# A change to a kernel

A Trainium2 kernel in raw Bass. Each change is traced through the code before it is run; then its result is given, and at the end why.

## The inputs

From the reference program:

~~~python
D_MODEL = 1024
BATCH = 1
SEQ = 128
DEPTH = 2
DEC_BATCH = 1
DEC_SEQ = 512
PAST_LEN = 128
GRID_W = 64
N_MIXERS = 2
N_MLA_LAYERS = (DEPTH + 1) // 2
N_NAT_LAYERS = DEPTH // 2
MLA_HEADS = 16
MLA_NOPE_DIM = 64
MLA_ROPE_DIM = 32
MLA_V_DIM = 64
MLA_Q_LORA = 384
MLA_KV_LORA = 256
MLA_IN_DIM = MLA_Q_LORA + MLA_KV_LORA + MLA_ROPE_DIM
MLA_SCALE = (MLA_NOPE_DIM + MLA_ROPE_DIM) ** -0.5
ROPE_THETA = 10000.0
NAT_HEADS = 16
NAT_HEAD_DIM = D_MODEL // NAT_HEADS
NAT_SCALE = NAT_HEAD_DIM ** -0.5
WIN_H = 8
WIN_W = 16
Q_COLS = WIN_W
K_COLS = 2 * WIN_W
N_COL_BLOCKS = GRID_W // Q_COLS
N_EXPERTS = 16
N_GROUPS = 4
EXPERTS_PER_GROUP = N_EXPERTS // N_GROUPS
TOPK_GROUPS = 1
TOP_K = 2
D_EXPERT = 256
Q_BLOCK = 128
NORM_EPS = 1e-6
NEG_INF = -1e30
kernel_name = 'hybrid_mla_natten_grouped_moe_diffusion_step'
~~~

The reference program's inputs, by name, type and shape:

~~~text
x_prompt: float32 [1, 128, 1024]
x_sample: float32 [1, 512, 1024]
cache_mla_ckv: float32 [1, 1, 128, 256]
cache_mla_krope: float32 [1, 1, 128, 32]
cache_nat_k: float32 [1, 1, 128, 16, 64]
cache_nat_v: float32 [1, 1, 128, 16, 64]
c: float32 [1, 1024]
c_ctx: float32 [1024]
w_ada: float32 [2, 1024, 6144]
b_ada: float32 [2, 6144]
norm_mix: float32 [2, 1024]
norm_ffn: float32 [2, 1024]
norm_final: float32 [1024]
mla_w_in: float32 [1, 1024, 672]
mla_q_norm: float32 [1, 384]
mla_w_uq: float32 [1, 384, 1536]
mla_kv_norm: float32 [1, 256]
mla_w_ukv: float32 [1, 256, 2048]
mla_w_o: float32 [1, 1024, 1024]
nat_w_qkv: float32 [1, 1024, 3072]
nat_rpb: float32 [1, 16, 15, 31]
nat_w_o: float32 [1, 1024, 1024]
w_router: float32 [1024, 16]
router_bias: float32 [16]
moe_w_gate: float32 [2, 16, 1024, 256]
moe_w_up: float32 [2, 16, 1024, 256]
moe_w_down: float32 [2, 16, 256, 1024]
~~~

## The kernel

This version passes the check below. Parts that the changes do not touch are left out, as marked.

~~~python
from contextlib import ExitStack
import numpy as np
import concourse.bass as bass
from concourse import mybir
F32 = mybir.dt.float32
I32 = mybir.dt.int32
U32 = mybir.dt.uint32
ALU = mybir.AluOpType
ACT = mybir.ActivationFunctionType
AXX = mybir.AxisListType.X
P = 128
D = 1024
KD = D // P
NT = 5
CTX = 4
TOK = NT * P
DEPTH = 2
# ... lines 18 to 23 left out
MLA_SCALE = float(QD) ** -0.5
# ... lines 25 to 35 left out
MAXT = E + XTILES
TILES = MAXT + 2
STAT = E - 1
# ... lines 39 to 53 left out
K_IOTA, K_LT, K_STEP, K_BASE, K_FIRST = 0, 128, 384, 388, 404
NK = 420
def constants():
# ... lines 57 to 83 left out
    k[:, K_IOTA:K_IOTA + P] = np.arange(1, P + 1)
# ... lines 85 to 89 left out
def build(nc, a, o):
    with ExitStack() as ctx:
        def sem(name):
            return ctx.enter_context(nc.semaphore(name))
# ... lines 94 to 99 left out
        R = sb("rows", 6 * D)
        BIG = sb("big", 20480)
# ... lines 102 to 109 left out
        rti = sb("slot_of", 6 * NT, P, U32)
# ... lines 111 to 118 left out
        def x_(t):
            return X[:, t * D:(t + 1) * D]
# ... lines 121 to 126 left out
        def big(off, n, k=None):
            assert off + n <= 20480
            v = BIG[:, off:off + n]
            return v if k is None else v.rearrange("p (k n) -> p k n", k=k)
        def bank(b, n=512, at=0):
            return PS[:, b * 512 + at:b * 512 + at + n]
# ... lines 133 to 165 left out
        yb = [big(13568 + i * D, D) for i in range(2)]
        grow = big(512, D)
        last_tok = big(1536, 15)
        moved_tok = big(1552, 13)
        last = big(1568, 26).rearrange("p (x n) -> p x n", x=2)
        moved = big(1600, 22).rearrange("p (x n) -> p x n", x=2)
        first_tok = big(1632, 1)
        tok_at, gate_at = info[:, 0:STAT], info[:, STAT:2 * STAT]
        place = big(9344, 2 * NT * P).rearrange("p (q n) -> p q n", n=P)
        in_tile = big(10624, 2 * NT * TILES).rearrange("p (q n) -> p q n", n=TILES)
        paid = big(10896, 4 * NT * TILES).rearrange("p (q x n) -> p q x n", x=2, n=TILES)
        vecs = big(7000, P)
        vecb = big(7128, P)
        lgT = [big(7040 + i * P, P) for i in range(2)]
        toep = BIG[0:H, 12416:12416 + 2 * ROWS * TOEP * ROWS].rearrange("h (v r d a) -> h v r d a", v=2, r=ROWS, a=ROWS)
# ... lines 181 to 186 stand in the diff
        pay2 = big(1920, NT)
        upto_M = [rt[:, MZ:MZ + E]] + [big(6400 + t * E, E) for t in range(NT - 1)]
        GU = [big(2304, 4096), big(15616, 4096), W[:, 0:4096], W[:, 4096:8192], HT[:, 0:4096]]
        DN = [W[:, 8192:10240], W[:, 10240:12288], R[:, 0:2048], R[:, 2048:4096]]
        gfin = HT[:, 4096:4096 + D]
        modD = nc.dram_tensor("modrows", [DEPTH, 2, 6 * D], F32).ap()
        toepD = nc.dram_tensor("toeplitz", [H, 2 * ROWS, TLEN], F32).ap()
        hD, xD = ([nc.dram_tensor(f"{n}rows{l}", [TOK + P, D], F32).ap() for l in range(DEPTH)] for n in "hx")
        s_const, s_x, s_vec, s_par, s_ck = (sem(n) for n in ("const_in", "x_in", "vec_in", "gains_and_router_in", "mlacache_in"))
        s_yz, s_toep, s_toepd, s_rows = (sem(n) for n in (
            "scratch_zeroed", "toep_built", "toep_stored", "bias_rows_and_rpb_in"))
        s_vt, s_vc, s_cond, s_sg = (sem(n) for n in ("vec_transposed", "vec_copied", "cond_ready", "cond_sigmoid"))
        s_dve, s_pool, s_act = sem("dve_chain"), sem("pool_chain"), sem("act_chain")
        NORMS = ("m0", "f0", "m1", "f1", "fin")
        n_sd, n_rs, n_ha, n_hd, n_tr, n_ta, n_td = (sem(f"norm_{n}") for n in (
            "sqrt", "rstd", "scaled", "h_dve", "transposed", "hT_act", "hT_dve"))
        n_st = sem("norm_stored")
# ... lines 204 to 214 left out
        x_rdy = sem("x_ready")
        r_ab = sem("rows_in")
        r_g = sem("gates_in")
        m_mm, m_b, m_cp, m_st, m_tr, m_md = (sem(f"ada_{n}") for n in ("products", "bias_in", "rows", "stored", "transposed", "columns"))
        w_in = [sem(f"w_in{i}") for i in range(5)]
        w_half = sem("w_in3_second_half")
        w_used = [sem(f"w_used{i}") for i in range(3)] + [None] * 2
        g_mm, g_ea, g_ed = (sem(f"products_{x}") for x in ("done", "taken_act", "taken_dve"))
# ... lines 223 to 225 left out
        l_sd, l_rs, l_n, l_tr, l_ta, l_td, l_rope, l_qr, k_rc = (sem(n) for n in (
            "lat_sqrt", "lat_rstd", "lat_normed", "lat_transposed", "lat_T_act", "lat_T_dve",
            "k_rope_ready", "q_rope_ready", "krope_copied"))
        a_s, a_mx, a_ex, a_ri, a_pt, a_pa, a_pd, a_pv, a_oc, a_o = (sem(f"att_{n}") for n in (
            "scores", "max", "exp", "rinv", "pT", "pT_act", "pT_dve", "pv", "oT_raw", "oT"))
        k_mm, k_ea, k_ed, q_mm, q_ea = (sem(n) for n in ("kT_done", "kT_act", "kT_dve", "qT_done", "qT_act"))
# ... lines 232 to 237 left out
        b_in = [sem(f"bias_in{i}") for i in range(4)]
        b_ok = sem("bias_masked")
        qk_mm, qk_ea, qk_ed = sem("qkT_done"), sem("qkT_act"), sem("qkT_dve")
        kc_in, kc_tr, kc_ta, kc_td = sem("natcache_in"), sem("kc_ko_transposed"), sem("kcT_kout_act"), sem("kcT_kout_dve")
        ko_out = sem("kout_stored")
        vs_in = sem("v_shifted")
        rr_lt, rr_lc, rr_lg, rr_sg, rr_m, rr_cnt, rr_tot, rr_tab, rr_hot, rr_info = (sem(n) for n in (
            "logitsT_parts", "logitsT_copied", "logits", "scores", "choice", "ranks", "choices_summed", "tile_table", "first_slots", "first_info"))
        u_in = [sem(f"expert_gateup_in{i}") for i in range(5)]
        d_in = [sem(f"expert_down_in{i}") for i in range(4)]
        DNS = (4, 4, 3, 3)
        e_gw, e_dw, e_gi, e_ys = ([[sem(f"moe{l}_{n}{i}") for i in range(2)] for l in range(DEPTH)] for n in (
            "gateup_in", "down_in", "rows_in", "y_stored"))
        e_tab, e_next = ([sem(f"moe{l}_{n}") for l in range(DEPTH)] for n in ("tables_ready", "last_tiles_moved"))
        c_in = [sem(f"x_back{t}") for t in range(NT)]
        (e_tr, e_ta, e_td, e_gu, e_sg, e_ga, e_ac, e_at, e_ae, e_dn, e_gr, e_yd) = (
            [sem(f"moe{l}_{n}") for l in range(DEPTH)] for n in (
# ... lines 255 to 260 stand in the diff
                 + [("ada", 0, j) for j in range(4, 12)] + [("wo0", 0, 0), ("wo0", 0, 1)] + [("ada", 1, j) for j in range(4)],
                 [("ada", 1, 4), ("qkv", 0, 4), ("qkv", 0, 5), ("ada", 1, 5), ("ada", 1, 6), ("ada", 1, 7)] + [("qkv", 0, 2), ("qkv", 0, 3)]
                 + [("ada", 1, 8), ("ada", 1, 9), ("qkv", 0, 0), ("ada", 1, 10), ("ada", 1, 11), ("qkv", 0, 1), ("wo1", 0, 0), ("wo1", 0, 1)]]
        SLOTS_ = [[0, 1, 2, 3, 0, 1, 2, 0, 2] + [0, 1] * 4 + [0, 1] + [2] * 4,
                  [4, 1, 2, 0, 0, 0, 1, 2, 0, 0, 1, 0, 0, 2, 0, 2]]
        def in_columns(i):
            return i % 12 < 4
        def col_rank(i):
            return i if i < 4 else i - 8
        def row_rank(i):
            return i - 4 if i < 12 else i - 8
        def ada_bank(i):
# ... lines 273 to 293 left out
        def _(sp):
# ... lines 295 to 324 left out
            for l in range(DEPTH):
# ... lines 326 to 348 left out
                sp.wait_ge(e_gi[l][1], 16)
# ... lines 350 to 353 left out
                sp.wait_ge(e_gi[l][0], 16)
# ... lines 355 to 371 left out
                trips = sp.value_load(rtx[0:1, 31:32], min_val=1, max_val=5)
                with sp.Fori(0, trips) as i:
                    free = sp.value_load(rtx[0:1, bass.ds(i + MAXT, 1)], min_val=11, max_val=21)
                    for j in range(2):
                        dn = sp.value_load(rtx[0:1, bass.ds(i * 2 + (STAT - 1 + j), 1)], min_val=0, max_val=E - 1)
                        gu = sp.value_load(rtx[0:1, bass.ds(i * 2 + (STAT + j), 1)], min_val=0, max_val=E - 1)
                        sp.wait_ge(e_dn[l], free + j)
                        sp.dma_start(DN[2 + j], a["down"][l][bass.ds(dn, 1)]).then_inc(e_dw[l][j], 16)
                        sp.wait_ge(e_gu[l], free + (j + 1))
                        sp.dma_start(GU[j], a["gu"][l][bass.ds(gu, 1)]).then_inc(e_gw[l][j], 16)
                sp.wait_ge(e_dn[l], trips * 2 + (STAT - 2))
                last = sp.value_load(rtx[0:1, bass.ds(trips * 2 + (STAT - 1), 1)], min_val=0, max_val=E - 1)
                sp.dma_start(DN[2], a["down"][l][bass.ds(last, 1)]).then_inc(e_dw[l][0], 16)
                if l == 0:
                    static_load(1, 1)
                    sp.wait_ge(c_in[2], 16)
                    for n in range(2, len(LOADS[1])):
# ... lines 389 to 395 stand in the diff
            sp.wait_ge(ko_out, 16)
        @block.gpsimd
        def _(pool):
            chain = [0]
            def link(ins):
                chain[0] += 1
                ins.then_inc(s_pool, 1)
                pool.wait_ge(s_pool, chain[0])
            def spread(dst, l, cond, m, sm):
                pool.dma_start(dst, bass.AP(modD.tensor, ((l * 2 + cond) * 48 + m) * P, [[0, P], [1, D]])).then_inc(sm, 16)
            def rows_in(s, l, m):
                for c in range(2):
# ... lines 408 to 431 left out
            for v, (d0, d1) in enumerate(((0, 31), (7, 23))):
                for r in range(ROWS):
                    ins = pool.tensor_scalar(toep[:, v, r, TOEP - 16 - d1:TOEP - 16 - d0, :], rpbr[:, 31 - d1:31 - d0, 7 - r:15 - r], -1.0, None, ALU.mult)
# ... lines 435 to 450 left out
            def rotate(src, dst, t, nh):
# ... lines 452 to 455 left out
                link(pool.tensor_tensor(tm[0], x1, cs, ALU.mult))
                link(pool.tensor_tensor(tm[1], x2, sn, ALU.mult))
                link(pool.tensor_tensor(tm[2], x1, sn, ALU.mult))
                link(pool.tensor_tensor(tm[3], x2, cs, ALU.mult))
                link(pool.tensor_tensor(dst[:, :, :, 0, :], tm[0], tm[1], ALU.subtract))
                return pool.tensor_tensor(dst[:, :, :, 1, :], tm[2], tm[3], ALU.add)
# ... lines 462 to 464 left out
                link(rotate(halves(lat[:, t, QL + KVL:IN_DIM], 1), halves(krw[:, t, :], 1), t, 1))
            pool.tensor_copy(krw[:, 5, :], lat[:, CTX, QL + KVL:IN_DIM]).then_inc(l_rope, 1)
            pool.wait_ge(l_n, 10)
            pool.dma_start(o["ckv"], lat[:, CTX, QL:QL + KVL]).then_inc(s_out, 16)
            pool.wait_ge(s_out, 32)
            pool.nop().then_inc(l_qr, 1)
            pool.wait_ge(g_ea, AT_EA["uq"] + 10)
            pool.wait_ge(g_ed, AT_ED["uq"] + 10)
            for t in range(4):
                v = q[:, t, :].rearrange("p (h n) -> p h n", h=H)[:, :, NOPE:QD].rearrange("p h (x f i) -> p h x f i", x=2, f=2)
                link(rotate(v, v, t, H))
            pool.nop().then_inc(l_qr, 1)
# ... lines 477 to 483 stand in the diff
                    pool.memset(biasb[i][:, :, 0:P], 0.0).then_inc(b_ok, 1)
                def bias_masks(h):
                    pool.wait_ge(b_in[h % 4], 48 * (h // 4 + 1) + 16)
                    for n, v in enumerate((0, 2)):
                        mask = const[:, C_MASK + n * LOCAL:C_MASK + (n + 1) * LOCAL]
                        b = biasb[h % 4][:, v, P:]
                        pool.tensor_tensor(b, b, mask, ALU.add).then_inc(b_ok, 1)
                for i in range(16, 24):
                    mod_rows(i)
                pool.wait_ge(kc_ta, 2)
                pool.wait_ge(kc_td, 2)
# ... lines 495 to 507 left out
            for l in range(DEPTH):
# ... lines 509 to 515 left out
                pool.dma_start(rk, a["const"][:, NCONST:]).then_inc(r_ab, 16)
                pool.wait_ge(x_rdy, hrow(s, NT))
                gates_in(s, l, 40)
                def rows_of(token, par):
                    pool.indirect_dma_start(gat[par], None, hD[l], bass.IndirectOffsetOnAxis(
                        ap=token.bitcast(U32), axis=0)).then_inc(e_gi[l][par], 16)
# ... lines 522 to 527 left out
                def add_rows(token, par):
                    pool.indirect_dma_start(xD[l], bass.IndirectOffsetOnAxis(ap=token.bitcast(U32), axis=0),
                                            yb[par], None, compute_op=ALU.add).then_inc(e_ys[l][par], 16)
                def last_token(n):
                    return last_tok[:, n:n + 1]
                def add_static(n):
                    pool.wait_ge(e_yd[l], n + 1)
                    if n:
                        pool.wait_ge(e_ys[l][(n - 1) % 2], 16 * ((n - 1) // 2 + 1))
                    add_rows(tok_at[:, n:n + 1], n % 2)
                for n in range(3, STAT + 2):
# ... lines 539 to 541 left out
                    rows_of(tok_at[:, n:n + 1] if n < STAT else last_token(n - STAT + 3), n % 2)
# ... lines 543 to 549 left out
                trips = pool.value_load(rtx[0:1, 31:32], min_val=1, max_val=5)
                with pool.Fori(0, trips) as i:
                    for par in range(2):
                        pool.wait_ge(e_gi[l][par], i * 16 + 16 * 8)
                        pool.wait_ge(e_ys[l][par], i * 16 + 16 * 7)
                    pool.nop().then_inc(e_gate, 1)
                    pool.tensor_copy(moved_tok, last_tok[:, 2:15]).then_inc(e_next[l], 1)
                    pool.wait_ge(e_next[l], i * 2 + 1)
                    pool.nop().then_inc(e_gate, 1)
                    pool.tensor_copy(last_tok[:, 0:13], moved_tok).then_inc(e_next[l], 1)
                    pool.wait_ge(e_next[l], i * 2 + 2)
                    pool.nop().then_inc(e_gate, 1)
                    for j in range(2):
                        pool.wait_ge(e_yd[l], i * 2 + (STAT + j))
                        pool.wait_ge(e_ys[l][1 - j], i * 16 + (112, 128)[j])
                        pool.nop().then_inc(e_gate, 1)
                        add_rows(last_token(j), j)
# ... lines 567 to 576 stand in the diff
                if w_used[w_slot(what, l, j)[0]] is not None:
                    pe.nop().then_inc(w_used[w_slot(what, l, j)[0]], 1)
            def transpose(dst, src, n=P):
                return pe.transpose(dst, src, const[0:n, C_ID:C_ID + n])
            def ada(l, j):
                i = l * 12 + (FRONT.index(j) if l * 12 + j < 4 else j)
                if i >= 2:
                    pe.wait_ge(m_cp, i if 4 <= i <= 16 else i - 1)
                if 13 <= i < 16:
                    pe.wait_ge(m_md, col_rank(i))
                slot = w_wait(pe, "ada", l, j)
                w = w_(slot, KD, 512)
# ... lines 589 to 673 left out
            def gemm_unit(name, u, n, ks, lhs, rhs, done=None):
# ... lines 675 to 918 left out
            def moe(l):
                trips = None
                def rows_T(par, gi):
                    pe.wait_ge(e_gi[l][par], gi)
# ... lines 923 to 933 left out
                def acts_T(ready):
                    pe.wait_ge(e_ac[l], ready)
# ... lines 936 to 938 left out
                def down(b, w_in_, w_ready, tiles, free, out=1):
                    pe.wait_ge(w_in_, w_ready)
                    pe.wait_ge(e_ae[l], tiles)
                    if free is not None:
                        pe.wait_ge(e_yd[l], free)
# ... lines 944 to 957 left out
                    acts_T(n + 1)
                pe.wait_ge(rr_tab, l + 1)
                trips = pe.value_load(rtx[0:1, 31:32], min_val=1, max_val=5)
                with pe.Fori(0, trips) as i:
                    rows_T(1, i * 16 + 16 * 8)
                    for j in range(2):
                        gateup(j, e_gw[l][j], i * 16 + 16, i * 2 + (STAT + 1 + j))
                        if j == 0:
                            rows_T(j, i * 16 + 16 * 8)
                        down(2 + j, e_dw[l][j], i * 16 + 16, i * 2 + (STAT + j), i * 2 + (STAT - 1 + j))
                        acts_T(i * 2 + (STAT + 1 + j))
                down(2, e_dw[l][0], trips * 16 + 16, trips * 2 + STAT, None, 3)
# ... lines 970 to 983 stand in the diff
                    wv.append(w_(w_wait(pe, "qkv", 0, 5), KD, 512))
                pe.wait_ge(n_ta, hcol("m1", t + 1))
                pe.wait_ge(n_td, hcol("m1", t + 1))
                v_unit(u)
                if u < 3:
                    x_transposes("m1", u + 2)
                if u in (5, 7, 9):
                    ada(1, 5 + (5, 7, 9).index(u))
                if u >= 8:
                    pe.wait_ge(g_mm, AT_MM["vproj"] + u + 1)
                    release("qkv", 0, u - 4)
            pe.wait_ge(kc_in, 32)
# ... lines 996 to 1071 left out
            pe.wait_ge(kc_ta, 2)
            pe.wait_ge(kc_td, 2)
            pe.wait_ge(g_ea, AT_EA["vproj"] + 5)
            pe.wait_ge(g_ed, AT_ED["vproj"] + 5)
            for w in range(NW + 3):
                if w < NW:
                    nat_scores(w)
                if w == 3:
                    pe.wait_ge(vs_in, 192)
                if 2 <= w < NW + 2:
                    nat_pT(w - 2)
                if w >= 3:
# ... lines 1084 to 1089 stand in the diff
            def link(ins):
                chain[0] += 1
                ins.then_inc(s_act, 1)
                act.wait_ge(s_act, chain[0])
            def rms(s, t):
                i = NORMS.index(s)
                ss, sd = (st[:, n + 5 * i:n + 5 * i + 5] for n in (0, 25))
                link(act.activation((HM if s == "m1" else HB)[t], x_(t), ACT.Square, accum_out=ss[:, t:t + 1]))
                act.activation(sd[:, t:t + 1], ss[:, t:t + 1], ACT.Sqrt, scale=1.0 / D, bias=const[:, C_EPS:C_EPS + 1]).then_inc(n_sd, 1)
            def warm(func):
                act.activation(st[:, 140:141], const[:, C_EPS:C_EPS + 1], func)
            def f_stage(l):
# ... lines 1102 to 1117 left out
                for t in range(NT):
# ... lines 1119 to 1127 left out
                    act.wait_ge(x_rdy, hrow(s, t + 1))
                    act.dma_start(xD[l][t * P:(t + 1) * P, :], x_(t)).then_inc(n_st, 16)
                    rms(s, t)
                    if 1 <= t < NT - 1:
                        scores(t - 1)
                        warm(ACT.Sqrt)
                warm(ACT.Sigmoid)
                store(NT - 1)
                columns(NT - 1)
                columns_2(NT - 1)
                parts(NT - 1)
                scores(NT - 1)
# ... lines 1140 to 1146 stand in the diff
                        act.wait_ge(n_ha, plain("fin", v + 1))
                        act.dma_start(o["y"][v * P:(v + 1) * P, :], HB[v]).then_inc(n_st, 16)
                act.wait_ge(n_st, stored("fin"))
            for t in range(NT):
                act.dma_start(x_(t), a["x"][t * P:(t + 1) * P, :]).then_inc(b_in[t] if t < 4 else s_x, 16)
            act.wait_ge(s_vc, 1)
            act.activation(st[:, 144:160], vecT[:, 0:16], ACT.Sigmoid).then_inc(s_sg, 1)
            act.wait_ge(s_const, 16)
            for t in range(NT + 1):
                if t < NT:
                    act.wait_ge(b_in[t] if t < 4 else s_x, 16)
                    rms("m0", t)
# ... lines 1159 to 1271 left out
            def moe(l):
                def rows_T(ready, b=3):
                    act.wait_ge(e_tr[l], ready)
                    act.activation(gatT[:, 0:4, :], bank(b).rearrange("p (c n) -> p c n", c=4), ACT.Copy).then_inc(e_ta[l], 1)
                def sigmoid(ready, free):
                    act.wait_ge(e_gu[l], ready)
                    if free is not None:
                        act.wait_ge(e_ga[l], free)
                    act.activation(sig, bank(0, DE), ACT.Sigmoid).then_inc(e_sg[l], 1)
                act.wait_ge(n_st, stored(f"f{l}"))
                rows_T(1, 4)
                for n in range(STAT):
                    sigmoid(n + 1, n or None)
                    if n < STAT - 1:
                        rows_T(n + 2)
                act.wait_ge(rr_tab, l + 1)
                trips = act.value_load(rtx[0:1, 31:32], min_val=1, max_val=5)
                with act.Fori(0, trips) as i:
                    rows_T(i * 2 + (STAT + 1))
                    for j in range(2):
                        sigmoid(i * 2 + (STAT + 1 + j), i * 2 + (STAT + j))
# ... lines 1293 to 1299 stand in the diff
                for t in range(NT):
                    act.dma_start(x_(t), xD[l][t * P:(t + 1) * P, :]).then_inc(c_in[t], 16)
            f_stage(0)
            moe(0)
            def v_out(u):
                act.wait_ge(g_mm, AT_MM["vproj"] + u + 1)
                t, j = WIN[u]
# ... lines 1307 to 1313 stand in the diff
                    act.wait_ge(n_tr, upto("m1", v + 1))
                    for k in range(4):
                        ins = act.activation(hT[:, k, v * P:(v + 1) * P], bank(2 * (v % 2), P, k * P), ACT.Identity,
                                             scale=mod[:, 1, v // CTX, k:k + 1], bias=mod[:, 0, v // CTX, k:k + 1])
                    ins.then_inc(n_ta, 1)
                if t == 3:
                    v_out(0)
            for u in (2, 4, 6, 8):
                v_out(u)
            act.wait_ge(kc_tr, 1)
            act.activation(kcT[:, 0:4, :], bank(0).rearrange("p (c n) -> p c n", c=4), ACT.Copy).then_inc(kc_ta, 1)
            for n in range(0, 16, 2):
# ... lines 1326 to 1352 left out
        def _(dve):
            chain = [0]
            def link(ins):
                chain[0] += 1
                ins.then_inc(s_dve, 1)
                dve.wait_ge(s_dve, chain[0])
            def tt(dst, x, y, op):
                return dve.tensor_tensor(dst, x, y, op)
            def rstd(s, t):
                i = NORMS.index(s)
                sd, rs = (st[:, n + 5 * i:n + 5 * i + 5] for n in (25, 50))
                dve.wait_ge(n_sd, upto(s, t + 1))
                dve.reciprocal(rs[:, t:t + 1], sd[:, t:t + 1]).then_inc(n_rs, 1)
# ... lines 1366 to 1372 stand in the diff
                    dve.wait_ge(n_rs, upto("fin", t + 1))
                    dve.scalar_tensor_tensor(out=HB[t], in0=x_(t), scalar=rs[:, t:t + 1], in1=gfin, op0=ALU.mult, op1=ALU.mult).then_inc(n_ha, 1)
            def mod_copy(i):
                dve.wait_ge(m_mm, i + 1)
                if col_rank(i) >= 1 and i != 12:
                    dve.wait_ge(m_tr, col_rank(i))
                if i == 12:
                    dve.wait_ge(m_st, 32 * 8)
                dve.tensor_copy(modrow[:, :], PS[:, ada_out_at(i):ada_out_at(i) + P]).then_inc(m_cp, 1)
            def mod_columns(i):
                l, j = divmod(i, 12)
                j = FRONT[j] if l == 0 else j
# ... lines 1385 to 1389 left out
                ins = tt(dst, src, vecT[:, at + 4 * j:at + 4 * j + 4].unsqueeze(1).to_broadcast([P, 2, 4]), ALU.add)
                if j >= 2:
                    link(ins)
                    gain = vecT[:, at + 16 + k0:at + 20 + k0].unsqueeze(1).to_broadcast([P, 2, 4])
                    ins = dve.scalar_tensor_tensor(out=dst, in0=dst, scalar=1.0, in1=gain, op0=ALU.add, op1=ALU.mult)
                ins.then_inc(m_md, 1)
            def ada_rows(i):
# ... lines 1397 to 1402 left out
                ins = tt(modrow[:, :], PS[:, ada_out_at(i):ada_out_at(i) + P], adab[:, 0:P], ALU.add)
                if i % 12 in (8, 9):
                    link(ins)
                    ins = dve.scalar_tensor_tensor(out=modrow[:, :], in0=modrow[:, :], scalar=1.0, in1=adab[:, P:2 * P], op0=ALU.add, op1=ALU.mult)
# ... lines 1407 to 1413 left out
            tt(condT[:, :].rearrange("p (k c) -> p c k", c=2), vecT[:, 0:16].rearrange("p (c k) -> p c k", c=2),
               st[:, 144:160].rearrange("p (c k) -> p c k", c=2), ALU.mult).then_inc(s_cond, 1)
            def x_scaled(t):
                rstd("m0", t)
                dve.wait_ge(n_rs, t + 1)
                dve.tensor_scalar(HB[t], x_(t), st[:, 50 + t:51 + t], None, ALU.mult).then_inc(n_ha, 1)
# ... lines 1420 to 1422 left out
            def modulated(ks):
                for c0, c1 in ((0, 256), (256, 512), (512, 640)):
                    for k in ks:
                        c = c0 // 512
                        h = hT[:, k, c0:c1]
                        ins = dve.tensor_scalar(h, h, mod[:, 1, c, k:k + 1], mod[:, 0, c, k:k + 1], ALU.mult, ALU.add)
# ... lines 1429 to 1463 left out
            def lat_norm(t):
# ... lines 1465 to 1471 left out
                for (c0, c1), i in (((0, QL), at), ((QL, QL + KVL), at + 1)):
                    dve.scalar_tensor_tensor(out=lat[:, t, c0:c1], in0=lat[:, t, c0:c1], scalar=st[:, i:i + 1],
                                             in1=latG[:, c0:c1], op0=ALU.mult, op1=ALU.mult).then_inc(l_n, 1)
# ... lines 1475 to 1477 left out
            def q_store(u):
                dve.wait_ge(g_mm, AT_MM["uq"] + u + 1)
                n, t = divmod(u, NT)
                dve.tensor_scalar(q[:, t, n * 384:(n + 1) * 384], bank(5, 384), MLA_SCALE, None, ALU.mult).then_inc(g_ed, 1)
# ... lines 1482 to 1527 left out
            def o_out(l, w):
# ... lines 1529 to 1532 left out
                tt(ot, ot, PS[:, RB:RB + P], ALU.mult).then_inc(a_o, 1)
# ... lines 1534 to 1554 left out
            def info_out(l):
                dve.wait_ge(rr_cnt, 8 * l + 6)
                dve.tensor_scalar(first_tok.bitcast(U32), bank(6, 1), const[:, C_SPARE:C_SPARE + 1], 2048.0, ALU.min, ALU.add).then_inc(rr_info, 1)
            def tables_out(l):
                dve.wait_ge(rr_cnt, 8 * l + 8)
                spare = const[:, C_SPARE:C_SPARE + 1]
                toks, gates = bank(6, TILES), bank(6, TILES, TILES)
                dve.tensor_scalar(tok_at.bitcast(U32), toks[:, 0:STAT], spare, 2048.0, ALU.min, ALU.add).then_inc(rr_info, 1)
                link(dve.tensor_copy(gate_at, gates[:, 0:STAT]))
                for at in (last_tok[:, 2:15], last[:, 0]):
                    dve.tensor_scalar(at.bitcast(U32), toks[:, STAT - 1:], spare, 2048.0, ALU.min, ALU.add)
                dve.tensor_copy(last[:, 1], gates[:, STAT - 1:]).then_inc(e_tab[l], 1)
            def f_stage(l):
# ... lines 1568 to 1575 left out
                hi, lo = rs_[:, 0:8], rs_[:, 8:16]
                g_a, g_b, g_c, gm = (rs_[:, 16 + 4 * n:20 + 4 * n] for n in range(4))
                key = rs_[:, 32:48]
                mx, km = rs_[:, 48:49], rs_[:, 49:50]
                u2 = rs_[:, 50:60].rearrange("p (t e) -> p t e", t=NT)
                sm = [rt[:, 920 + 5 * n:925 + 5 * n] for n in range(12)]
                ext, base = (rt[:, 1000 + 16 * n:1016 + 16 * n] for n in range(2))
                tx, cmp_, at = rt[0:1, 1100:1132], rt[0:1, 1140:1284], rt[:, 1290:1310]
                wide = big(2048, 256)
                first = rk[:, K_FIRST:K_FIRST + E]
# ... lines 1586 to 1589 left out
                def x_half(t, j):
                    u = 2 * t + j
                    dve.wait_ge(g_mm, AT_MM[f"wo{l}"] + u + 1)
                    tt(tmpw[j], bank(4 + j), row(4 + t // CTX)[:, j * 512:(j + 1) * 512], ALU.mult).then_inc(g_ed, 1)
                    dve.wait_ge(g_ed, AT_ED[f"wo{l}"] + u + 1)
                    xs = x_(t)[:, j * 512:(j + 1) * 512]
                    ins = tt(xs, xs, tmpw[j], ALU.add)
                    if j == 1:
                        ins.then_inc(x_rdy, 1)
                def h_rows(t):
# ... lines 1600 to 1603 left out
                    for j in range(2):
                        n = slice(j * 512, (j + 1) * 512)
                        link(dve.scalar_tensor_tensor(out=HB[t][:, n], in0=x_(t)[:, n], scalar=rs[:, t:t + 1], in1=row(t // CTX)[:, n],
                                                      op0=ALU.mult, op1=ALU.mult))
                        tt(HB[t][:, n], HB[t][:, n], row(2 + t // CTX)[:, n], ALU.add).then_inc(n_hd, 1)
# ... lines 1609 to 1611 left out
                def groups(t):
# ... lines 1613 to 1615 left out
                    link(tt(bi[:, t, :], sc[:, t, :], rt[:, 1320:1336], ALU.add))
                    b = bi[:, t, :].rearrange("p (g q j) -> p g q j", q=2, j=2)
                    h4, l4 = (v.rearrange("p (g q) -> p g q", q=2) for v in (hi, lo))
                    tt(h4, b[:, :, :, 0], b[:, :, :, 1], ALU.max)
                    link(tt(l4, b[:, :, :, 0], b[:, :, :, 1], ALU.min))
                    tt(g_a, h4[:, :, 0], h4[:, :, 1], ALU.max)
                    tt(g_b, h4[:, :, 0], h4[:, :, 1], ALU.min)
                    link(tt(g_c, l4[:, :, 0], l4[:, :, 1], ALU.max))
                    link(tt(g_b, g_b, g_c, ALU.max))
                    link(tt(g_a, g_a, g_b, ALU.add))
                def first_max(dst, v, n, minus):
                    link(reduce(mx, v, ALU.max))
                    link(dve.scalar_tensor_tensor(out=key[:, 0:n], in0=v, scalar=mx, in1=first[:, 0:n], op0=ALU.is_equal, op1=ALU.mult))
                    link(reduce(km, key[:, 0:n], ALU.max))
                    if minus:
                        link(dve.tensor_scalar(dst, first[:, 0:n], km, 1.0, ALU.is_equal, ALU.subtract))
                    else:
                        link(dve.tensor_scalar(dst, first[:, 0:n], km, None, ALU.is_equal))
                def choose(t):
                    first_max(gm, g_a, G4, True)
                    m = ms[:, t, :]
                    link(dve.scalar_tensor_tensor(out=m.rearrange("p (g j) -> p g j", j=4), in0=gm.unsqueeze(2).to_broadcast([P, G4, 4]), scalar=-NEG,
                                                  in1=bi[:, t, :].rearrange("p (g j) -> p g j", j=4), op0=ALU.mult, op1=ALU.add))
                    for c in range(2):
                        first_max(oh[c][:, t, :], m, E, False)
                        if c == 0:
                            link(dve.scalar_tensor_tensor(out=m, in0=oh[0][:, t, :], scalar=3 * NEG, in1=m, op0=ALU.mult, op1=ALU.add))
                    ins = tt(M[:, t, :], oh[0][:, t, :], oh[1][:, t, :], ALU.add)
                    if t in (0, NT - 1):
                        ins.then_inc(rr_m, 1)
                    else:
                        link(ins)
                        tt(upto_M[t], upto_M[t - 1], M[:, t, :], ALU.add).then_inc(rr_m, 1)
                def first_places(t):
                    dve.wait_ge(rr_cnt, 8 * l + max(t + 1, 2))
                    link(dve.scalar_tensor_tensor(out=u2[:, t], in0=rank[:, t, 0:2], scalar=1.0, in1=M[:, t, 0:2], op0=ALU.add, op1=ALU.mult))
                    dve.tensor_scalar(hot[0][:, t, :], rk[:, K_IOTA:K_IOTA + P], u2[:, t, 0:1], None, ALU.is_equal).then_inc(rr_hot, 1)
# ... lines 1653 to 1676 left out
                dve.tensor_scalar(pay2, const[:, C_TOK:C_TOK + NT], 2048.0, None, ALU.subtract)
# ... lines 1678 to 1680 left out
                for t in range(NT):
                    ins = dve.tensor_scalar(hot[1][:, t, :], rk[:, K_IOTA:K_IOTA + P], u2[:, t, 1:2], None, ALU.is_equal)
                ins.then_inc(rr_hot, 1)
                tt(upto_M[NT - 1], upto_M[NT - 2], M[:, NT - 1, :], ALU.add).then_inc(rr_tot, 1)
                link(tt(tm, oh[0], sc, ALU.mult))
                link(reduce(sm[4], tm, ALU.add))
                link(tt(tm, oh[1], sc, ALU.mult))
                link(reduce(sm[5], tm, ALU.add))
# ... lines 1689 to 1692 left out
                link(tt(sm[6], sm[4], sm[5], ALU.add))
                link(dve.reciprocal(sm[7], sm[6]))
                for c in range(2):
                    tt(sm[10 + c], sm[4 + c], sm[7], ALU.mult)
                dve.wait_ge(rr_cnt, 8 * l + 7)
                w3 = wide[:, 0:E * 4].rearrange("p (e j) -> p e j", j=4)
                link(tt(w3, total.unsqueeze(2).to_broadcast([P, E, 4]), rk[:, K_STEP:K_STEP + 4].unsqueeze(1).to_broadcast([P, E, 4]), ALU.is_gt))
                link(reduce(ext, w3, ALU.add))
                w4 = wide.rearrange("p (e f) -> p e f", f=E)
                link(tt(w4, rk[:, K_LT:K_LT + E * E].rearrange("p (e f) -> p e f", f=E), ext.unsqueeze(1).to_broadcast([P, E, E]), ALU.mult))
                link(reduce(base, w4, ALU.add))
                incl = rt[:, 1032:1048]
                tt(incl, base, ext, ALU.add)
                link(dve.scalar_tensor_tensor(out=base, in0=base, scalar=float(P), in1=rk[:, K_BASE:K_BASE + E], op0=ALU.mult, op1=ALU.add))
                link(dve.scalar_tensor_tensor(out=pos, in0=rank, scalar=float(P), in1=base.unsqueeze(1).to_broadcast([P, NT, E]),
                                              op0=ALU.is_ge, op1=ALU.mult))
                link(tt(pos, pos, rank, ALU.add))
                link(tt(pos, pos, const[:, C_E128:C_E128 + E].unsqueeze(1).to_broadcast([P, NT, E]), ALU.add))
                for c in range(2):
                    link(tt(tm, oh[c], pos, ALU.mult))
                    link(reduce(sm[8 + c], tm, ALU.add))
# ... lines 1714 to 1717 left out
                link(dve.tensor_scalar(at, rti[:, n:], 1.0, None, ALU.add))
                link(tt(in_tile, rk[:, K_IOTA:K_IOTA + TILES].unsqueeze(1).to_broadcast([P, n, TILES]),
                        at[:, 0:n].unsqueeze(2).to_broadcast([P, n, TILES]), ALU.is_equal))
                for c in range(2):
                    q = slice(c * NT, (c + 1) * NT)
                    tt(paid[:, q, 0], in_tile[:, q], pay2.unsqueeze(2).to_broadcast([P, NT, TILES]), ALU.mult)
                tt(paid[:, :, 1], in_tile, rt[:, 970:980].unsqueeze(2).to_broadcast([P, n, TILES]), ALU.mult)
                tt(place, rk[:, K_IOTA:K_IOTA + P].unsqueeze(1).to_broadcast([P, n, P]),
                   at[:, n:].unsqueeze(2).to_broadcast([P, n, P]), ALU.is_equal).then_inc(rr_hot, 1)
# ... lines 1727 to 1730 left out
                link(tt(cm, incl[0:1, :].unsqueeze(1).to_broadcast([1, XTILES, E]),
                        const[0:1, C_X9:C_X9 + XTILES].unsqueeze(2).to_broadcast([1, XTILES, E]), ALU.is_le))
                link(reduce(tx[:, E:MAXT], cm, ALU.add))
                link(dve.tensor_scalar(tx[:, E:MAXT], tx[:, E:MAXT], float(E - 1), None, ALU.min))
                link(dve.tensor_scalar(cmp_[:, 0:4], const[0:1, C_EVEN:C_EVEN + 4], incl[0:1, E - 1:E], None, ALU.is_le))
                link(reduce(cmp_[:, 4:5], cmp_[:, 0:4], ALU.add))
                link(dve.tensor_scalar(tx[:, 31:32], cmp_[:, 4:5], 1.0, None, ALU.add))
                dve.tensor_copy(rtx[:, :], tx).then_inc(rr_tab, 1)
            def moe(l):
                def rows_T(ready):
                    dve.wait_ge(e_tr[l], ready)
                    dve.tensor_copy(gatT[:, 4:8, :], bank(4).rearrange("p (c n) -> p c n", c=4)).then_inc(e_td[l], 1)
                def acts(gate, ready, free):
                    dve.wait_ge(e_sg[l], ready)
                    tt(sig, sig, bank(0, DE), ALU.mult).then_inc(e_ga[l], 1)
                    dve.wait_ge(e_ga[l], ready)
                    if free is not None:
                        dve.wait_ge(e_at[l], free)
                    dve.scalar_tensor_tensor(out=actv, in0=sig, scalar=gate, in1=bank(0, DE, DE),
                                             op0=ALU.mult, op1=ALU.mult).then_inc(e_ac[l], 1)
                def acts_T(ready):
                    dve.wait_ge(e_at[l], ready)
                    dve.tensor_copy(actT, bank(5, DE).rearrange("p (c n) -> p c n", c=2)).then_inc(e_ae[l], 1)
                def gate_rows(token, first, second):
                    tok = token.bitcast(U32)
                    dve.tensor_scalar(rs_[:, 120:121], tok, float(CTX * P), None, ALU.is_lt)
                    dve.tensor_scalar(rs_[:, 121:122], tok, float(CTX * P), None, ALU.is_ge).then_inc(e_gr[l], 1)
                    dve.wait_ge(e_gr[l], first)
# ... lines 1759 to 1771 stand in the diff
                    if n == 2:
                        dve.wait_ge(e_tab[l], 1)
                    acts(gate_at[:, n:n + 1], n + 1, n or None)
                    if n < STAT - 1:
                        rows_T(n + 2)
                    if n:
                        y_out(n, 3 * n, (n - 1) % 2, (n - 1) // 2 * 16 or None)
                    acts_T(n + 1)
                    if n < STAT - 1:
                        gate_rows(tok_at[:, n:n + 1], 3 * n + 1, 3 * n + 2)
                base = 3 * (STAT - 1)
                trips = dve.value_load(rtx[0:1, 31:32], min_val=1, max_val=5)
                with dve.Fori(0, trips) as i:
                    rows_T(i * 2 + (STAT + 1))
                    dve.wait_ge(e_gr[l], i * 8 + base)
                    gate_rows(last[:, 0, 0:1], i * 8 + (base + 1), i * 8 + (base + 2))
                    for j in range(2):
                        at = 1 + j
                        acts(last[:, 1, at:at + 1], i * 2 + (STAT + 1 + j), i * 2 + (STAT + j))
                        if j == 0:
                            rows_T(i * 2 + (STAT + 2))
                        acts_T(i * 2 + (STAT + 1 + j))
                        y_out(i * 2 + (STAT + j), i * 8 + (base + 3 + 3 * j), j, i * 16 + 16 * 7)
                        if j == 0:
                            gate_rows(last[:, 0, at:at + 1], i * 8 + (base + 4), i * 8 + (base + 5))
                    dve.wait_ge(e_gr[l], i * 8 + (base + 6))
                    dve.tensor_copy(moved, last[:, :, 2:13]).then_inc(e_gr[l], 1)
                    dve.wait_ge(e_gr[l], i * 8 + (base + 7))
# ... lines 1800 to 1813 stand in the diff
                    at = 50 + 5 * NORMS.index("m1") + t
                    dve.tensor_scalar(HM[t], x_(t), st[:, at:at + 1], None, ALU.mult).then_inc(n_ha, 1)
                if t == NT:
                    v_out(1)
                if t >= 1:
                    v = t - 1
                    dve.wait_ge(n_tr, upto("m1", v + 1))
                    for k in range(4, 8):
                        ins = dve.tensor_scalar(hT[:, k, v * P:(v + 1) * P], bank(2 * (v % 2) + 1, P, (k - 4) * P),
                                                mod[:, 1, v // CTX, k:k + 1], mod[:, 0, v // CTX, k:k + 1], ALU.mult, ALU.add)
                    ins.then_inc(n_td, 1)
            for n, u in enumerate((1, 3, 5, 7, 9)):
# ... lines 1826 to 1830 left out
            for n in range(16):
                if n % 2:
                    u = QK[n]
                    dve.wait_ge(qk_mm, n + 1)
                    if u < 8:
                        dve.tensor_scalar(qT[:, u, :], bank(0, 640), -NAT_SCALE, None, ALU.mult).then_inc(qk_ed, 1)
# ... lines 1837 to 1843 left out
            for w in range(NW + 3):
                if w < NW:
                    p, i = divmod(w, NT)
                    t = ORDER[i]
                    for par in range(2):
# ... lines 1849 to 1854 left out
                        if t < CTX:
# ... lines 1856 to 1861 left out
                            dve.tensor_tensor_reduce(out=Pn[w % 3][par].rearrange("p (k a) -> p k a", a=ROWS),
                                                     in0=bank(2 * (w % 2) + par, 384).rearrange("p (k a) -> p k a", a=ROWS), in1=bias,
                                                     scale=1.0, scalar=-3 * NEG, op0=ALU.add, op1=ALU.min, accum_out=neg).then_inc(a_mx, 1)
# ... lines 1865 to 1919 left out
    ins = {n[3:]: nc.dram_tensor(n, v.shape, F32, kind="ExternalInput").ap() for n, v in arrays.items()}
# ... lines 1921 to 1928 left out
~~~

## The check

Each version is built for the chip and then run in the instruction-level simulator with its race detector on. The run must end, and the outputs must be finite and agree with the reference within bounds. A version can fail by a data race, a semaphore race, a deadlock, NaN or inf, wrong values, a read of memory that it has not written, or a refusal by the build. The simulator fills memory that was never written with NaN and refuses most reads of bytes that still belong to an earlier tile.

## Change 1, to the kernel above

~~~diff
--- before.py
+++ after.py
@@ -181,6 +181,9 @@
         rpbs = BIG[0:H, 4500:4500 + 31 * 15].rearrange("h (d r) -> h d r", r=15)
         rpbr = rpbs[:, ::-1, :]
         zero = big(3400, D)
+        last_hot = big(2304, NT * P).rearrange("p (t n) -> p t n", t=NT)
+        def sum_bank(t):
+            return 2 if t % 2 else 4
         rk = big(0, NK)
         hot = [big(at, NT * P).rearrange("p (t n) -> p t n", t=NT) for at in (512, 1152)]
         rs_ = big(1792, 128)
@@ -255,6 +258,7 @@
                 "rowsT", "rowsT_act", "rowsT_dve", "gateup", "sigmoid", "silu", "acts", "actsT", "actsT_sbuf",
                 "down", "gate_rows", "y_rows"))
         s_out = sem("outputs")
+        e_hot, e_lr, x_ad = sem("last_tile_onehots_and_rows"), sem("last_tile_sums"), sem("residual_summed")
         e_gate = sem("gather_may_start")
         FRONT = (0, 2, 1, 3)
         LOADS = [[("ada", 0, j) for j in FRONT] + [("win", 0, 0), ("win", 0, 1), ("uq", 0, 0), ("uq", 0, 1), ("ukv", 0, 0)]
@@ -389,7 +393,7 @@
                         static_load(1, n)
                         if n == 8:
                             sp.wait_ge(s_toepd, 16)
-                            sp.wait_ge(c_in[NT - 1], 16)
+                            sp.wait_ge(x_ad, NT)
                             for h in range(4):
                                 bias_in_head(h)
             sp.wait_ge(s_out, 16 * 3)
@@ -477,7 +481,7 @@
             for i in range(4, 12):
                 mod_rows(i)
             def attention_1():
-                pool.wait_ge(c_in[NT - 1], 16)
+                pool.wait_ge(x_ad, NT)
                 pool.dma_start(kcr, a["natk"]).then_inc(kc_in, 16)
                 pool.dma_start(nvc, a["natv"]).then_inc(kc_in, 16)
                 for i in range(4):
@@ -567,10 +571,6 @@
                         pool.wait_ge(e_tr[l], i * 2 + (STAT + 1 + j))
                         pool.nop().then_inc(e_gate, 1)
                         rows_of(last_token(3 + j), 1 - j)
-                pool.wait_ge(e_yd[l], trips * 2 + STAT)
-                pool.wait_ge(e_ys[l][1], trips * 16 + 16 * 7)
-                pool.nop().then_inc(e_gate, 1)
-                add_rows(last_token(2), 0)
         @block.tensor
         def _(pe):
             def release(what, l=0, j=0):
@@ -970,14 +970,25 @@
                 pe.wait_ge(e_dn[l], trips * 2 + STAT)
                 pe.wait_ge(e_ta[l], trips * 2 + STAT)
                 pe.wait_ge(e_td[l], trips * 2 + STAT)
+            def last_rows(l):
+                pe.wait_ge(e_hot, (NT + 1) * (l + 1))
+                for t in range(NT):
+                    if t >= 2:
+                        pe.wait_ge(x_ad, NT * l + t - 1)
+                    for n in range(2):
+                        ins = pe.matmul(bank(sum_bank(t) + n), last_hot[:, t, :], yb[0][:, n * 512:(n + 1) * 512], start=True, stop=True)
+                    ins.then_inc(e_lr, 1)
             out_projection(0)
             moe(0)
             def v_unit(u):
                 t, j = WIN[u]
                 gemm_unit("vproj", u, 512, KD, lambda k: hT[:, k, t * P:(t + 1) * P], lambda k: wv[j][:, k, :])
             ada(1, 4)
+            last_rows(0)
             x_transposes("m1", 0)
+            pe.wait_ge(x_ad, NT - 1)
             x_transposes("m1", 1)
+            pe.wait_ge(x_ad, NT)
             wv = [w_(w_wait(pe, "qkv", 0, 4), KD, 512)]
             for u, (t, j) in enumerate(WIN):
                 if u == 2:
@@ -1084,6 +1095,7 @@
                     nat_pv(w - 3)
             out_projection(1)
             moe(1)
+            last_rows(1)
         @block.scalar
         def _(act):
             chain = [0]
@@ -1140,7 +1152,7 @@
             def norm_fin():
                 for t in range(NT + 2):
                     if t < NT:
-                        act.wait_ge(c_in[t], 32)
+                        act.wait_ge(x_ad, NT + t + 1)
                         rms("fin", t)
                     if t >= 2:
                         v = t - 2
@@ -1293,7 +1305,9 @@
                         if j == 0:
                             rows_T(i * 2 + (STAT + 2))
                 warm(ACT.Sqrt)
-                act.wait_ge(e_ys[l][0], trips * 16 + 16 * 8)
+                for par in range(2):
+                    act.wait_ge(e_gi[l][par], trips * 16 + 16 * 8)
+                act.wait_ge(e_ys[l][0], trips * 16 + 16 * 7)
                 act.wait_ge(e_ys[l][1], trips * 16 + 16 * 7)
                 if l == 0:
                     act.wait_ge(m_mm, 17)
@@ -1307,7 +1321,7 @@
                 act.activation(nv[:, t, j * 512:(j + 1) * 512], bank(4), ACT.Copy).then_inc(g_ea, 1)
             for t in range(NT + 1):
                 if t < NT:
-                    act.wait_ge(c_in[t], 16)
+                    act.wait_ge(x_ad, t + 1)
                     rms("m1", t)
                 if t >= 1:
                     v = t - 1
@@ -1366,7 +1380,10 @@
             def norm_fin():
                 i = NORMS.index("fin")
                 rs = st[:, 50 + 5 * i:55 + 5 * i]
+                summed(1, 0)
                 for t in range(NT):
+                    if t < NT - 1:
+                        summed(1, t + 1)
                     rstd("fin", t)
                     if t == 0:
                         dve.wait_ge(r_ab, 80 * 2 + 16)
@@ -1759,13 +1776,13 @@
                     dve.tensor_scalar(grow, row(4), rs_[:, 120:121], None, ALU.mult).then_inc(e_gr[l], 1)
                     dve.wait_ge(e_gr[l], second)
                     dve.scalar_tensor_tensor(out=grow, in0=row(5), scalar=rs_[:, 121:122], in1=grow, op0=ALU.mult, op1=ALU.add).then_inc(e_gr[l], 1)
-                def y_out(ready, gates, par, free, b=1):
+                def y_out(ready, gates, par, free, b=1, done=e_yd[l]):
                     dve.wait_ge(e_dn[l], ready)
                     dve.wait_ge(e_gr[l], gates)
                     if free is not None:
                         dve.wait_ge(e_ys[l][par], free)
                     tt(yb[par][:, 0:512], bank(b), grow[:, 0:512], ALU.mult)
-                    tt(yb[par][:, 512:], bank(b + 1), grow[:, 512:], ALU.mult).then_inc(e_yd[l], 1)
+                    tt(yb[par][:, 512:], bank(b + 1), grow[:, 512:], ALU.mult).then_inc(done, 1)
                 dve.wait_ge(r_g, 32 * (2 * l + 2))
                 tables_out(l)
                 for n in range(STAT):
@@ -1800,14 +1817,29 @@
                     dve.tensor_copy(last[:, :, 0:11], moved).then_inc(e_gr[l], 1)
                 dve.wait_ge(e_gr[l], trips * 8 + base)
                 gate_rows(last[:, 0, 0:1], trips * 8 + (base + 1), trips * 8 + (base + 2))
-                y_out(trips * 2 + STAT, trips * 8 + (base + 3), 0, trips * 16 + 16 * 7, 3)
+                tok = last[:, 0, 0:1].bitcast(U32)
+                for t in range(NT):
+                    ins = dve.tensor_scalar(rs_[:, 122 + t:123 + t], tok, float(t * P - 1), None, ALU.subtract)
+                link(ins)
+                for t in range(NT):
+                    dve.tensor_scalar(last_hot[:, t, :], rk[:, K_IOTA:K_IOTA + P], rs_[:, 122 + t:123 + t], None, ALU.is_equal).then_inc(e_hot, 1)
+                y_out(trips * 2 + STAT, trips * 8 + (base + 3), 0, trips * 16 + 16 * 7, 3, e_hot)
+            def summed(l, t):
+                dve.wait_ge(c_in[t], 16 * (l + 1))
+                dve.wait_ge(e_lr, NT * l + t + 1)
+                x = x_(t)
+                tt(x[:, 0:512], x[:, 0:512], bank(sum_bank(t)), ALU.add)
+                tt(x[:, 512:], x[:, 512:], bank(sum_bank(t) + 1), ALU.add).then_inc(x_ad, 1)
             f_stage(0)
             moe(0)
             def v_out(u):
                 dve.wait_ge(g_mm, AT_MM["vproj"] + u + 1)
                 t, j = WIN[u]
                 dve.tensor_copy(nv[:, t, j * 512:(j + 1) * 512], bank(5)).then_inc(g_ed, 1)
+            summed(0, 0)
             for t in range(NT + 1):
+                if t < NT - 1:
+                    summed(0, t + 1)
                 if t < NT:
                     rstd("m1", t)
                     dve.wait_ge(n_rs, upto("m1", t + 1))
~~~

### Trace

1. Hunks in order.
 - `last_hot = big(2304, NT*P)`: BIG columns 2304..2944. `sum_bank`: banks 4,5 for even t and 2,3 for odd t.
 - New semaphores `e_hot`, `e_lr`, `x_ad`.
 - SP and Pool attention loads wait `x_ad` at NT instead of `c_in[NT-1]`.
 - Pool's last `add_rows(last_token(2), 0)` and its waits go.
 - PE gains `last_rows(l)`, two `x_ad` waits between the m1 transposes, and a call after `moe(1)`.
 - ACT: `rms` for fin and m1 wait `x_ad`; the x reload waits both `e_gi`, and a lower `e_ys[l][0]`.
 - DVE: `y_out` takes `done`; five one-hots are built from `rs_[:, 122:127]`; `summed` adds the PSUM rows to x, interleaved into m1 and fin.

2. Arithmetic of the one-hot. `tables_out` writes the token index into `last[:, 0]` as U32, the same view that `gate_rows` reads. The new scalar is `tok - (t*128 - 1)`, and `K_IOTA` holds 1..128. For tok=130: t=0 gives 131 (no match), t=1 gives 3, matching iota column 2, which is token 128+2. The matmul contracts over slot partitions, so out[token] = sum of `yb[0][slot]` over matching slots. Do padding slots leak? The scratch has `TOK + P` rows; a spare index is taken to be at least 640, which gives at least 129 at t=4, so no match. The constant's own line is left out, but a spare index below 640 would already have read or touched real rows. Padding rows must be finite, since 0 times NaN is NaN; they come from gathered scratch rows, for which a `scratch_zeroed` semaphore exists, though its lines are left out.

3. Is index 0 of `last` the tile formerly added through `last_token(2)`? `last_tok[:, 2:15]` and `last[:, 0]` receive the same `toks[:, STAT - 1:]`, and both shift by 2 per trip. They agree, and the unchanged `gate_rows(last[:, 0, 0:1], ...)` uses that same entry.

4. Operands on DVE. `rs_` is 128 wide, so columns 122..126 fit beside 120 and 121. `link(ins)` waits on the fifth subtract before the comparisons read; the Trainium skill warns that a same-engine read after write needs a semaphore, and this is one, with ScalarE/VectorE queues strict FIFO. `rk` at 0..420 must still hold iota. `grow` begins at 512 and the printed moe buffers lie above that. The places of `sig`, `actv` and `gat` are left out.

5. Does `last_hot` overwrite a live GU[0], 2304..6400? SP trip i loads GU[0] to `e_gw` i*16+16, and PE trip i consumes exactly that count. In the last trip DVE's `acts` for j=1 waits `e_sg`, which ACT raises after `e_gu` reached `i*2 + (STAT+1+j)`. Both gateups have therefore read GU, and SP has no later GU load in that layer. Closed.

6. Counts. `e_hot`: five one-hots plus the final `y_out` give 6 per layer; PE waits 6, then 12, so no increment can be missing. `e_yd` now stops at trips*2+14. Its largest printed remaining waits are `i*2 + (STAT + j)` at i=trips-1, j=1, which is trips*2+14, and `down`'s trips*2+13. Both are met.

7. `e_ys`: before the loop Pool needs 112 on each parity, seven adds each; each trip adds 16 to each. The total is trips*16+112 per parity, so ACT's new pair is exact and asks nothing of the removed DMA. Final `y_out` waits `e_ys[0]` at trips*16+112 before it rewrites `yb[0]`. `e_gi`: PE takes 128+16i from each parity in trip i, and Pool then gathers once more on each, ending at trips*16+128. ACT's wait is reachable and covers those last unread gathers.

8. Residual order. ACT reloads xD only after all `e_ys` and, in layer 0, `m_mm` 17. `summed` waits `c_in[t]` at 16 or 32 and `e_lr` at NT*l+t+1. Its second add raises `x_ad` after the first in FIFO order. ACT then squares x, and DVE's later scale waits `n_rs`, which follows ACT's square.

9. Banks. The final `down(..., 3)` uses 3,4, and `y_out` reads them. `last_rows` t=0 writes 4,5 only after `e_hot` counts that `y_out`. t=2 waits `x_ad` 1, t=3 waits 2, t=4 waits 3, each the sum that frees its pair. In layer 1 those become 6, 7, 8. Each matmul is one 512-column fp32 bank with `start=True`. `x_transposes("m1", 0)` uses 0,1; transpose 1 uses 2,3 and waits `x_ad` 4, after t=3's sum. `v_unit` on 4,5 waits `x_ad` 5. The bank of `ada(1, 4)` is left out; if its rows were read late, it had to avoid banks 0..5 in the old order as well, since transposes and v units followed there.

10. Is there a cycle in m1? DVE does sum 0, sum 1, scale 0, sum 2, scale 1, then waits for transpose 0. By then `x_ad` is 3, so PE has finished t=4 and transposes 0. DVE then does sum 3 (`x_ad` 4) and scale 2, then waits for transpose 1; PE's NT-1 wait is met. Next come sum 4 (`x_ad` 5), scale 3 and a wait for transpose 2, which PE reaches after `v_unit(0)`, using columns 0 already written. ACT's rms t itself waits for sum t, and DVE performs it before needing that rms. Fin has no PE wait beyond `x_ad` 6..8, and sum t+1 precedes rstd t. No cycle.

11. Early release. `c_in` can now complete before the last down. SP's static loads n=2..7 then write weight slots 0..2; the printed final down reads `DN[2]` in R, not W. `bias_in_head` and Pool's NAT cache loads wait `x_ad` 5, after every `last_rows` read. Square writes HM[0] or HB[0] at `x_ad` 1 or 6 while PE still reads `yb[0]` and `last_hot`. Do these overlap? The lines placing HM and HB are left out, so this remains the one open access.

12. Weighing: counts, bank hand-offs, queue order and values all close on printed lines. The riskiest new access is `last_rows` re-using banks 4,5 and 2,3 under DVE sums, closed by `pe.wait_ge(x_ad, NT * l + t - 1)`. The residual risk is a race through the unseen HM or HB placement or an unseen overlay of `rk`. The forecast is a pass.

Verdict before the run: it passes the check (chance of passing: 75 in 100).

### Result

The version passed the check.

## Why change 1 passed

A near version failed with a data race:

~~~text
RaceCondition: Single-core race (core 0)
WRITE(big) without proper synchronization with prior op WRITE(big) that updates moe0_rows_in0 to 144, but this WRITE only waited on moe0_rows_in0 >= 128. The prior op is SDMA packets on SWDGE queue 0 (qPoolDynamic) engines 0,1,2,3,4,5,6,7,8,9,10,11,12,13,14,15 (#93 on engine 0).
Prior Instruction I-1003 :  PL DMACopy out=[dt.float32@big_set+7296:[[20480, 128], [1, 1024]]] in=[dt.float32@hrows0_set:[[1024, 768], [1, 1024]], dt.uint32@big_set+1540:[[20480, 128], [1, 1]], R[Pool_last_index_1001]] queue=qPoolDynamic mode=Copy oob_is_err=True cce_op=AluOpType.bypass single_packet=False ant_dge_precooked=False  update:S[moe0_rows_in0]+=16
[cut]
~~~

From that version to this one:

~~~diff
--- before.py
+++ after.py
@@ -1306,4 +1306,6 @@
                             rows_T(i * 2 + (STAT + 2))
                 warm(ACT.Sqrt)
+                for par in range(2):
+                    act.wait_ge(e_gi[l][par], trips * 16 + 16 * 8)
                 act.wait_ge(e_ys[l][0], trips * 16 + 16 * 7)
                 act.wait_ge(e_ys[l][1], trips * 16 + 16 * 7)
~~~

Deleting the tail `add_rows(last_token(2), 0)` also deletes the proof that the final gather on parity 0 had landed. In each trip Pool issues the `j == 1` add, then `rows_of(last_token(3 + j), 1 - j)`, a gather on parity 0. In the last trip no one reads that gather: PE's `rows_T` waits reach only `i * 16 + 16 * 8`.

The near version kept `e_ys` waits at `trips * 16 + 16 * 7`. The parity-0 gather is issued after the adds those waits count, so nothing waited for it. The message fits one trip: the gather raises `moe0_rows_in0` to 144 = 16 + 128, while the later write to `big` had waited only for 128. That later instruction is cut from the message, so which buffer it fills is unknown.

The new loop `act.wait_ge(e_gi[l][par], trips * 16 + 16 * 8)` asks for exactly 144 on both parities. ACT issues the `xD` reload only after it, and the reload feeds `c_in`, `x_ad` and the later loads.

In the kernel before the change the tail add was issued after the gathers on Pool's queue, and ACT waited for it at `trips * 16 + 16 * 8`. By the Trainium skill's DMA page, each engine's semaphore write lands after all its earlier writes, so that likely protected the gathers. The rule that decides the case is the message's: the overwriting op must be ordered after the prior DMA's full count, or, as with the removed tail add, after that of a later DMA on the same queue that vouches for it.

On a chip. No chip run of this version is shown, and a pass in the simulator leaves that open.

The trace in hindsight. The forecast was right. Step 7 decided it: it counted `e_gi` to trips*16+128 and saw that ACT's wait covers the "last unread gathers". Step 12 nevertheless called the bank hand-off the riskiest access.

Step 10, "By then `x_ad` is 3, so PE has finished t=4 and transposes 0", is false: 3 only lets t=4 start, and DVE's next wait is for transposes 0. The absence of a cycle stands. Step 11, "static loads n=2..7", is one short: `static_load(1, n)` for n = 8 also precedes `sp.wait_ge(x_ad, NT)`, so it is n=2..8; slots remain 0..2. Step 11's "`c_in` can now complete before the last down" is false for layer 0, the layer of those loads: there ACT first waits for `m_mm` at 17, by the printed counts that of `ada(1, 4)`, which PE issues after `moe(0)` and its wait on `e_dn`. It holds for layer 1 only.

Steps 2, 4, 9 and 11 leaned on left-out lines: the spare constant, other buffers' places, the `ada(1, 4)` bank, and HM and HB. In the simulator the pass settles the HM/HB doubt for this input.

To carry over. When a final DMA and the wait on it are removed, list every earlier DMA on that queue whose completion it vouched for, and check that each unread one gets a wait for its own full count, or for that of another later DMA that vouches for it, before its buffer is reused.
